# A change to a kernel

A Trainium2 kernel in raw Bass. Each change is traced through the code before it is run; then its result is given, and at the end why.

## The inputs

From the reference program:

~~~python
D_MODEL = 1024
BATCH = 1
SEQ = 512
DEPTH = 1
HEAD_DIM = 64
HEADS_PER_GROUP = 4
DILATION_GROUPS = ((128, 1), (512, 4), (2048, 16))
N_GROUPS = len(DILATION_GROUPS)
N_ATTN_HEADS = N_GROUPS * HEADS_PER_GROUP
ATTN_WIDTH = N_ATTN_HEADS * HEAD_DIM
ATTN_OUT_WIDTH = HEADS_PER_GROUP * HEAD_DIM
QUERY_BLOCK = 128
CONV_WIDTH = D_MODEL // 2
CONV_KERNEL = 31
N_BRANCHES = 2
SPLIT_POINTS = (ATTN_WIDTH, 2 * ATTN_WIDTH, 3 * ATTN_WIDTH, 3 * ATTN_WIDTH + 2 * CONV_WIDTH)
IN_COLS = 3 * ATTN_WIDTH + 2 * CONV_WIDTH + N_BRANCHES * D_MODEL
N_BUCKETS = 32
MAX_DISTANCE = 2048
N_EXPERTS = 16
N_EXPERT_GROUPS = 4
EXPERTS_PER_GROUP = N_EXPERTS // N_EXPERT_GROUPS
TOP_K = 2
D_FF_EXPERT = D_MODEL
MOE_BLOCK = 128
ALPHA = (2 * DEPTH) ** 0.25
BETA = (8 * DEPTH) ** -0.25
LN_EPS = 1e-5
kernel_name = "hybrid_dilated_attn_conformer_grouped_moe_deepnorm"
_drawn_inputs = setup_inputs
def setup_inputs(seed: int = 0) -> dict:
    key = jax.random.key(seed)
    ks = jax.random.split(key, 18)
    f32 = jnp.float32
    def nrm(k, shape, fan_in, scale=1.0):
        return jax.random.normal(k, shape, f32) * (scale * fan_in ** -0.5)
    def gain(k, shape):
        return 1.0 + 0.02 * jax.random.normal(k, shape, f32)
    def small(k, shape):
        return 0.02 * jax.random.normal(k, shape, f32)
    x = jax.random.normal(ks[0], (BATCH, SEQ, D_MODEL), f32)
    w_in = nrm(ks[1], (DEPTH, D_MODEL, IN_COLS), D_MODEL)
    w_in = w_in.at[..., 2 * ATTN_WIDTH:3 * ATTN_WIDTH].multiply(BETA)
    return {
        "x": x,
        "w_in": w_in,
        "w_attn_out": nrm(ks[2], (DEPTH, ATTN_OUT_WIDTH, D_MODEL), ATTN_OUT_WIDTH),
        "w_conv_out": nrm(ks[3], (DEPTH, CONV_WIDTH, D_MODEL), CONV_WIDTH),
        "w_o": nrm(ks[4], (DEPTH, D_MODEL, D_MODEL), D_MODEL, BETA),
        "conv_w": nrm(ks[5], (DEPTH, CONV_KERNEL, CONV_WIDTH), CONV_KERNEL),
        "conv_b": small(ks[6], (DEPTH, CONV_WIDTH)),
        "conv_ln_g": gain(ks[7], (DEPTH, CONV_WIDTH)),
        "conv_ln_b": small(ks[8], (DEPTH, CONV_WIDTH)),
        "ln_mix_g": gain(ks[9], (DEPTH, D_MODEL)),
        "ln_mix_b": small(ks[10], (DEPTH, D_MODEL)),
        "expert_w_gate_up": nrm(ks[11], (DEPTH, N_EXPERTS, D_MODEL, 2 * D_FF_EXPERT), D_MODEL, BETA),
        "expert_w_down": nrm(ks[12], (DEPTH, N_EXPERTS, D_FF_EXPERT, D_MODEL), D_FF_EXPERT, BETA),
        "ln_ffn_g": gain(ks[13], (DEPTH, D_MODEL)),
        "ln_ffn_b": small(ks[14], (DEPTH, D_MODEL)),
        "router_w": nrm(ks[15], (D_MODEL, N_EXPERTS), D_MODEL),
        "rel_bias": 0.5 * jax.random.normal(ks[16], (N_BUCKETS, N_ATTN_HEADS), f32),
    }
def setup_inputs(seed=0):
    import zlib
    import numpy as np
    out = dict(_drawn_inputs(seed))
    spreads = {}
    factors = {'conv_b': 6.404,
     'conv_ln_g': 25.363,
     'conv_ln_b': 64.631,
     'ln_ffn_g': 20.876,
     'ln_ffn_b': 21.752,
     'rel_bias': 20.761,
     'ln_mix_b': 2.702,
     'w_attn_out': 3.86}
    for name, (base, spread) in spreads.items():
        noise = np.random.default_rng([zlib.crc32(name.encode()), seed]).standard_normal(out[name].shape)
        drawn = base * np.exp(spread * noise) if base else spread * noise
        out[name] = __import__('jax').numpy.asarray(drawn.astype(out[name].dtype))
    for name, factor in factors.items():
        out[name] = (out[name] * factor).astype(out[name].dtype)
    return out
~~~

## The kernel

This version passes the check below. Parts that the changes do not touch are left out, as marked.

~~~python
from contextlib import ExitStack
import math
import numpy as np
import concourse.bass as bass
from concourse import mybir
F32 = mybir.dt.float32
F32R = mybir.dt.float32r
I32 = mybir.dt.int32
ALU = mybir.AluOpType
ACT = mybir.ActivationFunctionType
AX = mybir.AxisListType
P = 128
D = 1024
S = 512
NT = S // P
# ... lines 16 to 20 left out
GW = HPG * HD
# ... lines 22 to 27 left out
NE = 16
# ... lines 29 to 34 left out
CH = 2048
CC = CH // KT
RM, HM = 3, 2
RE = 16
AHEAD = 2
GU, DN = 8, 4
TAB = 32
MAXOV = TAB - 1 - NE
HALF = P // 2
STRIP = 32
STACK = 32 + HPG
FRONT = KT // 2
SHARE = (2, 3, 1, 1, 1, 4, 2, 6, 1, 3, 3, 3, 3, 3, 2, 2)
WIDE = 7
BY_PLACE = (0, 1, WIDE, 5, 9, 10, 11, 12, 13, 6, 14, 15, 2, 3, 4, 8)
FIXED = NE - 1
SECOND = TAB - 1
SKIP = 8 * S
STEPS = [(i, half) for i in range(FIXED) for half in ((None,) if SHARE[i] <= 3 else (0, 1))]
EXTRA = len(STEPS) - FIXED
# ... lines 55 to 65 left out
    i, half = STEPS[j]
# ... lines 67 to 74 left out
    gate, down, at = [], [], 0
    for j, (i, half) in enumerate(STEPS):
# ... lines 77 to 82 left out
GATE_AT, DOWN_AT, STATIC = chunk_places()
SPLIT = {GATE_AT[j] + c for j, (_, half) in enumerate(STEPS) if half is not None for c in range(gates(half))}
# ... lines 85 to 88 left out
    for half in range(2):
# ... lines 90 to 125 left out
    plan, at = {}, 0
# ... lines 127 to 138 left out
def build(nc, x, w_in, w_attn_out, w_conv_out, w_o, conv_w, conv_b, conv_ln_g, conv_ln_b,
# ... lines 140 to 142 left out
    with ctx:
        base = (nc.sbuf_base + 63) // 64 * 64
        KB = 1024
        def at(name, shape, dt, kb):
            return nc.alloc_sbuf_tensor_at(name, shape, dt, offset=base + int(kb * KB)).ap()
        def sem(name):
            return ctx.enter_context(nc.semaphore(name))
# ... lines 150 to 178 left out
        RAW_KB = (184.5, 160, 168.5, 176.5, 152, 40, 48, 32, 56, 72, 64, 80, 0, 8, 16, 24)
        raw_e = [at(f"raw_e{s}", [P, CH], F32, RAW_KB[s]) for s in range(RE)]
        raw_0 = at("raw_0", [P, CH], F32, 112)
        raw_1 = [at(f"raw_1{k}", [P, D], F32, (120, 148)[k]) for k in range(2)]
        xe = [at(f"xe{s}", [P, D], F32, (104, 108)[s]) for s in range(2)]
        xe2 = at("xe2", [HALF, D], F32, 112)
# ... lines 185 to 190 stand in the diff
        x1T = [at("x1T0", [P, D], F32, 128), at("x1T1", [P, D], F32, 132)]
        strip = at("strip", [P, 3, 512], F32, 136)
        hT = [at(f"hT{s}", [P, 3, 4, 2, STRIP], F32, (142, 130)[s]) for s in range(2)]
        gate_diag = at("gate_diag", [P, 2, NT, P], F32, 112)
        xt_strip = [at(f"xt_strip{s}", [P, KT * (3, 6)[s] * STRIP], F32, (145, 124)[s]) for s in range(2)]
        yt = [at(f"yt{t}", [P, 2, D], F32, (0, 8, 16, 24)[t]) for t in range(NT)]
# ... lines 197 to 199 left out
        def tiny(name, shape, dt=F32):
            n = int(np.prod(shape[1:])) * 4
            t = at(name, shape, dt, small[0])
            small[0] += (n + 31) // 32 * 32 / KB
            return t
# ... lines 205 to 207 left out
        iota = tiny("iota", [P, P])
# ... lines 209 to 211 left out
        cst = tiny("cst", [P, 112])
# ... lines 213 to 233 left out
        gwt = tiny("gwt", [P, 2, NT])
# ... lines 235 to 238 left out
        lshift = tiny("lshift", [P, NE])
        nmr = tiny("nmr", [P, NT, 1])
        warm = tiny("warm", [P, 1])
        ex = tiny("ex", [P, 8, NE])
# ... lines 243 to 257 stand in the diff
        pairs_r = at("pairs_r", [STACK, 2, P], F32R, 110)
        mxT = at("mxT", [HPG, S], F32, 118)
        assert base + small[0] * KB <= nc.sbuf_usable_end, small
        ps = ctx.enter_context(nc.psum_tensor("ps", [P, 8, S], F32)).ap()
        grow = nc.dram_tensor("grow", [HPG, NG, GTW], F32).ap()
# ... lines 263 to 269 stand in the diff
        M_USES = [len(range(SHARED[s], NM, RM)) if s in SHARED else 0 for s in range(RE)]
        front_in, front_hi, front_lo = sem("front_in"), sem("front_hi"), sem("front_lo")
        hi_ready, lo_ready = sem("hi_ready"), sem("lo_ready")
        chunk_used = sem("chunk_used")
# ... lines 274 to 280 stand in the diff
        mix_split = sem("mix_split")
        proj_done, proj_evac, pair_used = sem("proj_done"), sem("proj_evac"), sem("pair_used")
        glu_sig, glu_done = sem("glu_sig"), sem("glu_done")
        conv_op = sem("conv_op")
        att_s, s_add, s_max, att_exp, r_den, att_p = (sem(n) for n in
                                                      ("att_s", "s_add", "s_max", "att_exp", "r_den", "att_p"))
        att_t, pt_evac, att_o, o_evac = sem("att_t"), sem("pt_evac"), sem("att_o"), sem("o_evac")
        ln_den, lse_ready, lse_T, mixv, mix_exp, mix_F, mixc, aT_sum, aT_hi, aT_ready = (
            sem(n) for n in ("ln_den", "lse_ready", "lse_T", "mixv", "mix_exp", "mix_F", "mixc", "aT_sum", "aT_hi",
                             "aT_ready"))
        cT_done, cstat, cnorm, cb_T, c_silu, c_hi, c_ready = (
            sem(n) for n in ("cT_done", "cstat", "cnorm", "cb_T", "c_silu", "c_hi", "c_ready"))
        sig1, sig0 = sem("sig1"), sem("sig0")
        mcv, mga, merged_sum, m_hi, m_ready = (sem(n) for n in ("mcv", "mga", "merged_sum", "m_hi", "m_ready"))
        xr_in, wo_done, wo_used, lnv, x1_ready = (
            sem(n) for n in ("xr_in", "wo_done", "wo_used", "lnv", "x1_ready"))
        x1_T, x1T_sb, logits, rv, r_exp, sel_ready, rank_mm, tables = (
            sem(n) for n in ("x1_T", "x1T_sb", "logits", "rv", "r_exp", "sel_ready", "rank_mm", "tables"))
        newton, residual = sem("newton"), sem("residual")
        ln1_scaled, ln1_gain = sem("ln1_scaled"), sem("ln1_gain")
        rwv, rw_sum, nmr_ready = sem("rwv"), sem("rw_sum"), sem("nmr_ready")
        row_T, row_sb, x1n_out = (sem(n) for n in ("row_T", "row_sb", "x1n_out"))
        diag_ready, sum_ready, fin_last, hT_moved = (
            sem(n) for n in ("diag_ready", "sum_ready", "fin_last", "hT_moved"))
        pool_set, lnf_in = sem("pool_set"), sem("lnf_in")
        idv, sel_blk, idx_mm = (sem(n) for n in ("idv", "sel_blk", "idx_mm"))
        xe_in = [sem(f"xe_in{s}") for s in range(2)]
        xe_late, second, xe_T, xt_ready = (sem(n) for n in ("xe_late", "second", "xe_T", "xt_ready"))
        silu_done, he_ready, he_T, hT_ready = (sem(n) for n in ("silu_done", "he_ready", "he_T", "hT_ready"))
        yc_ready, ye_ready, y_late, ye_free = (sem(n) for n in ("yc_ready", "ye_ready", "y_late", "ye_free"))
        y_out = [sem(f"y_out{s}") for s in range(2)]
        slots_clear, dest_ready, slots_out, slots_in, pidx = (
            sem(n) for n in ("slots_clear", "dest_ready", "slots_out", "slots_in", "pidx"))
        steps_begun = sem("steps_begun")
        fin_s, fv, fin_ready, lgv, crstd, lrstd, frstd, csd, lsd, fsd = (
            sem(n) for n in ("fin_s", "fv", "fin_ready", "lgv", "crstd", "lrstd", "frstd", "csd", "lsd", "fsd"))
        out_st = sem("out_st")
# ... lines 318 to 345 left out
            flat = xt_strip[i % 2] if isinstance(i, int) else xt_strip[1]
            return flat[:, 0:KT * n].rearrange("p (k c) -> p k c", c=n)
        def wide_rows(i, g, o):
# ... lines 349 to 354 stand in the diff
        block = ctx.enter_context(nc.Block())
        @block.sync
        def _(sp):
            def fetch(slot, src):
                dst = raw_e[slot]
                if len(src.shape) == 3:
                    dst = dst.rearrange("p (k c) -> p k c", k=2)
                sp.dma_start(dst, src).then_inc(raw_in[slot], 16)
            def fetch_half(slot, src):
                dst = raw_e[slot].rearrange("p (k t c) -> p k t c", k=2, t=2)
                for k in range(2):
                    sp.dma_start(dst[:, k], src[:, k]).then_inc(raw_in[slot], 16)
# ... lines 367 to 375 left out
            def load(p, src):
                sp.wait_ge(chunk_used, freed_by(p) + 1)
# ... lines 378 to 381 left out
            def load_late(p, slot, src):
                sp.wait_ge(chunk_used, p - 11)
                fetch(slot, src)
            sp.dma_start(ident, c_square[0]).then_inc(sq_in, 16)
            for t in range(NT):
                sp.dma_start(xt[:, t], x_v[:, t]).then_inc(token_in[t], 16)
            for n in range(NM):
# ... lines 389 to 400 left out
                dst, src = in_tiles(raw_m[n % RM], n), mixer_source(n)
                if n == 0:
                    sp.dma_start(dst[:, 0:FRONT], src[:, 0:FRONT]).then_inc(front_in, 16)
                    dst, src = dst[:, FRONT:], src[:, FRONT:]
# ... lines 405 to 415 left out
            sp.wait_ge(wo_used, 3)
            for slot in (8, 9):
                fetch(slot, early[slot])
            sp.wait_ge(wo_done, NT)
# ... lines 420 to 423 left out
            sp.wait_ge(tables, 1)
# ... lines 425 to 434 left out
            nblk = sp.value_load(eti[0:1, TAB:TAB + 1], min_val=0, max_val=MAXOV) + NE
            with sp.Fori(FIXED, nblk) as i:
                cur = sp.value_load(eti[0:1, bass.ds(i, 1)], min_val=0, max_val=NE - 1)
                prev = sp.value_load(eti[0:1, bass.ds(i - 1, 1)], min_val=0, max_val=NE - 1)
                for c in range(GU):
                    load_late(i * 12 + LATE + c, c, gate_source(cur, None, c))
                for c in range(DN):
                    load_late(i * 12 + LATE + GU + c, GU + c, down_source(prev, c))
            final = sp.value_load(eti[0:1, bass.ds(nblk - 1, 1)], min_val=0, max_val=NE - 1)
            for c in range(DN):
                load_late(nblk * 12 - 4 + c, c, down_source(final, c))
            sp.wait_ge(chunk_used, nblk * 12 - 9)
            for j, v in enumerate((ln_ffn_g, ln_ffn_b)):
# ... lines 448 to 454 stand in the diff
            for t in range(NT):
                if t < NT - 1:
                    sp.wait_ge(fin_ready, t + 1)
                else:
                    sp.wait_ge(fin_last, 1)
                sp.dma_start(out_v[t], ot[t]).then_inc(out_st, 16)
            sp.wait_ge(out_st, 16 * NT)
# ... lines 462 to 467 stand in the diff
            pool.dma_start(cwt_rows[TAPS + 1:TAPS + 2], conv_ln_g).then_inc(cw_in, 16)
            pool.dma_start(cwt_rows[TAPS + 2:TAPS + 3], conv_ln_b).then_inc(cw_in, 16)
            pool.dma_start(btab, c_bucket).then_inc(tab_in, 16)
# ... lines 471 to 474 left out
            for g in range(NG):
                pool.dma_start(bass.AP(gtab.tensor, g * HPG * P * GTW, [[GTW, P], [P * GTW, HPG], [1, GTW]]),
                               bass.AP(grow.tensor, g * GTW, [[0, P], [NG * GTW, HPG], [1, GTW]])).then_inc(gt_out, 16)
            pool.wait_ge(gt_out, 16 * NG)
            for a in range(2):
                pool.dma_start(bm[:, a], bass.AP(gtab.tensor, a * P * GTW + P - 1,
                                                     [[GTW - 1, P], [2 * P * GTW, 2], [1, 2 * P]])
                               ).then_inc(bm_in, 16)
# ... lines 483 to 494 stand in the diff
            pool.memset(xe[1], 0.0).then_inc(pool_set, 1)
            pool.wait_ge(cleared, 2)
            pool.dma_start(slotd.rearrange("(s i) c -> s (i c)", s=P), empty).then_inc(slots_clear, 16)
# ... lines 498 to 500 left out
            def fetch_rows(dst, index, table, done):
                pool.indirect_dma_start(dst, None, table, bass.IndirectOffsetOnAxis(index, 0),
                                        bounds_check=S - 1, oob_is_err=False).then_inc(done, 16)
            def store_rows(index, src, done):
                pool.indirect_dma_start(yd, bass.IndirectOffsetOnAxis(index, 0), src, None,
                                        bounds_check=2 * S - 1, oob_is_err=False).then_inc(done, 16)
            def gather(i):
# ... lines 508 to 530 stand in the diff
            pool.wait_ge(slots_clear, 16)
            pool.wait_ge(dest_ready, 1)
            for t in range(NT):
                for k in range(2):
                    pool.indirect_dma_start(slotd, bass.IndirectOffsetOnAxis(dsti[:, k, t:t + 1], 0), rows[:, t, k], None,
                                            bounds_check=P * TAB - 1, oob_is_err=False).then_inc(slots_out, 16)
            pool.wait_ge(slots_out, 16 * 2 * NT)
            pool.dma_start(slots, slotd.rearrange("(s i) c -> s (i c)", s=P)).then_inc(slots_in, 16)
            pool.wait_ge(slots_in, 16)
            gather(2)
            for i in range(1, FIXED - 1):
                gather(i + 2)
                scatter(i - 1)
            scatter(FIXED - 2)
            pool.wait_ge(tables, 1)
            nblk = pool.value_load(eti[0:1, TAB:TAB + 1], min_val=0, max_val=MAXOV) + NE
# ... lines 547 to 553 stand in the diff
                pool.sem_inc(steps_begun, 1)
                store_rows(sidx[0:HALF], ye[0][0:HALF], y_late)
                pool.wait_ge(y_late, (i - FIXED + 2) * 16)
                pool.sem_inc(ye_free, 1)
# ... lines 558 to 570 stand in the diff
                pe.matmul(dst, a1, b1, start=first, stop=False)
                pe.matmul(dst, a2, b2, start=False, stop=False)
            def with_lo(dst, a, b, last):
                return pe.matmul(dst, a, b, start=False, stop=last)
            pe.wait_ge(pool_set, 1)
# ... lines 576 to 890 left out
            def gate_chunk(i, c, w, xt, bank):
                for g in range(strips_of(i)):
                    for s in range(4):
                        at_ = slice(s * STRIP, (s + 1) * STRIP)
# ... lines 895 to 897 left out
            def half_gate_chunk(i, c, w, xt, bank):
                for k in (2 * c, 2 * c + 1):
                    for g in range(strips_of(i)):
                        for s in range(4):
                            at_ = slice(s * STRIP, (s + 1) * STRIP)
# ... lines 903 to 907 left out
            def down_chunk(i, c, w, h):
                for g in range(strips_of(i)):
                    for k in range(2):
                        for o in range(2):
                            at_ = slice((2 * k + o) * STRIP, (2 * k + o + 1) * STRIP)
# ... lines 913 to 917 left out
            def last_down_chunk(c, w, h):
                for k in (2 * c, 2 * c + 1):
                    for g in range(SHARE[FIXED]):
                        for s in range(4):
                            at_ = slice(s * STRIP, (s + 1) * STRIP)
                            col = k % 2 * D + s * 256
                            mm = pe.matmul(ps[at_, 0, g * 256:(g + 1) * 256], h[:, g, k % 4, k // 4],
                                           w[:, col:col + 256], start=(k == 0 and g == 0), stop=(k == KT - 1),
                                           skip_group_check=True)
                mm.then_inc(chunk_used, 1)
            def half_down_chunk(i, half, c, w, h):
                for k in (2 * c, 2 * c + 1):
                    for g in range(strips_of(i)):
                        for s in range(4):
                            at_ = slice(s * STRIP, (s + 1) * STRIP)
# ... lines 933 to 995 left out
            USES = [M_USES[s] + sum(1 + (q in SPLIT) for q in range(STATIC) if ring_slot(q) == s)
                    for s in range(RE)]
            def late_gate_up(i):
                pe.wait_ge(xt_ready, i)
                pe.wait_ge(he_ready, i + EXTRA)
                for c in range(GU):
                    pe.wait_ge(raw_in[c], (i - FIXED + USES[c] + 1) * 16)
                    gate_chunk(i, c, raw_e[c], rows_of(i), gate_bank(i))
                transpose_rows(i + 1, i + EXTRA)
            def late_down(i, first, nth, h, following=None):
                pe.wait_ge(hT_ready, i + EXTRA + 1)
                pe.wait_ge(ye_ready, i)
                if following is not None:
                    pe.wait_ge(hT_moved, following - FIXED + 1)
                    pe.sem_inc(steps_begun, 1)
                for c in range(DN):
                    pe.wait_ge(raw_in[first + c], (nth + USES[first + c]) * 16)
                    last_down_chunk(c, raw_e[first + c], h)
                    if following is not None and c == DN - 2:
                        transpose_hidden(following + EXTRA, following + 1)
# ... lines 1016 to 1018 left out
                gate_up(j)
                down(j - 1)
            pe.wait_ge(tables, 1)
            nblk = pe.value_load(eti[0:1, TAB:TAB + 1], min_val=0, max_val=MAXOV) + NE
# ... lines 1023 to 1046 stand in the diff
                act.wait_ge(raw_in_m[n % RM], 16 * (n // RM + 1))
                if n == PAIR + HM:
                    act.wait_ge(pair_used, 2)
                elif HM <= n < 24 + HM:
# ... lines 1051 to 1053 left out
                act.activation(hi_m[n % HM], raw_m[n % RM], ACT.Copy).then_inc(hi_ready, 1)
            def deviation(t, wait, n, done):
                act.wait_ge(wait, n)
                act.activation(sd[:, t], mv[:, t, 1:2], ACT.Sqrt, bias=cst[:, 36:37]).then_inc(done, 1)
            act.wait_ge(sq_in, 16)
            cut_at = FRONT * CC
            for k in range(KT):
                act.wait_ge(xT_done, k + 1)
                act.activation(xh[:, k], ps[:, k], ACT.Copy).then_inc(xh_ready, 1)
                if k == 1:
                    act.wait_ge(front_in, 16)
                    act.activation(hi_m[0][:, 0:cut_at], raw_m[0][:, 0:cut_at], ACT.Copy).then_inc(front_hi, 1)
            act.wait_ge(raw_in_m[0], 16)
            act.activation(hi_m[0][:, cut_at:], raw_m[0][:, cut_at:], ACT.Copy).then_inc(hi_ready, 1)
            def evacuate(s):
# ... lines 1069 to 1075 left out
                elif s in (12, 13):
                    act.activation(vv[0][:, 2 * (s - 12):2 * (s - 12) + 2],
                                   ps[:, s % 2].rearrange("p (i c) -> p i c", i=2), ACT.Copy).then_inc(proj_evac, 1)
# ... lines 1079 to 1111 left out
            def outputs_T(u):
# ... lines 1113 to 1116 left out
                src = ps[:, 6, 0:2 * P].rearrange("p (m c) -> p m c", m=2)
                act.activation(tokens(oT[:, g], g, i), src, ACT.Copy).then_inc(o_evac, 1)
            for s in range(58):
                n, first, last = chunk_of_step(s)
# ... lines 1121 to 1209 left out
            def rows(i):
                act.wait_ge(xe_T, i)
                n = min(slots_of(i), P)
                dst = rows_of(i)
                for k in range(KT):
                    ins = act.activation(dst[:, k, 0:n], ps[:, 6 + k // 4, k % 4 * n:(k % 4 + 1) * n], ACT.Identity,
                                         scale=gb[:, 0, k:k + 1], bias=gb[:, 1, k:k + 1])
                if isinstance(i, int) and i == WIDE:
                    for k in range(KT):
                        ins = act.activation(dst[:, k, P:P + HALF], ps[:, 5, k * HALF:(k + 1) * HALF], ACT.Identity,
                                             scale=gb[:, 0, k:k + 1], bias=gb[:, 1, k:k + 1])
                ins.then_inc(xt_ready, 1)
            def output(i, used):
                n = strips_of(i)
                act.wait_ge(chunk_used, used)
                if not (isinstance(i, int) and i == 0):
                    act.wait_ge(ye_ready, i)
                if not isinstance(i, int):
                    act.wait_ge(ye_free, i - FIXED + 2)
                    for g in range(n):
                        for o in range(2):
                            ins = act.activation(ye[0][g * STRIP:(g + 1) * STRIP, o * 256:(o + 1) * 256],
                                                 ps[o * STRIP:(o + 1) * STRIP, 0, g * 256:(g + 1) * 256], ACT.Copy)
                elif n <= 3:
                    ins = act.activation(strip[0:HALF, 0:n], ps[HALF:P, 0:n], ACT.Copy)
                else:
                    act.wait_ge(y_out[i % 2], i // 2 * 16)
                    for g in range(n):
                        for o in range(2):
                            ins = act.activation(wide_rows(i, g, o),
                                                 ps[o * STRIP:(o + 1) * STRIP, g // 2, g % 2 * 256:(g % 2 + 1) * 256],
                                                 ACT.Copy)
                ins.then_inc(yc_ready, 1)
# ... lines 1243 to 1248 stand in the diff
                for k in range(KT):
                    col = k % 4 * P + k // 4 * n0
                    ins = act.activation(rows_of(0)[:, k], ps[:, 7, col:col + n0], ACT.Identity,
                                         scale=gb[:, 0, k:k + 1], bias=gb[:, 1, k:k + 1])
                    if k % 2:
                        ins.then_inc(row_sb, 1)
            picked()
            turned()
            act.activation(warm, cst[:, 36:37], ACT.Silu)
            rows(1)
            silu(0, GU)
            for j in range(1, len(STEPS)):
                i, half = STEPS[j]
                silu(j, GATE_AT[j] + gates(half))
                if half != 0:
                    rows(i + 1)
                before, part = STEPS[j - 1]
                if part != 0:
                    output(before, DOWN_AT[j - 1] + downs(part))
            act.wait_ge(tables, 1)
            nblk = act.value_load(eti[0:1, TAB:TAB + 1], min_val=0, max_val=MAXOV) + NE
            with act.Fori(FIXED, nblk) as i:
                silu(i + EXTRA, i * 12 + LATE + GU)
# ... lines 1272 to 1278 stand in the diff
                    act.wait_ge(frstd, 3 * t + 3)
                    act.wait_ge(lgv, t + 1)
                    act.activation(ot[t], ot[t], ACT.Copy, scale=rstd[:, t]).then_inc(fin_s, 1)
        @block.vector
        def _(dve):
# ... lines 1284 to 1301 left out
            def conv(ops):
                for j, k in ops:
                    t = conv_at[0]
                    w = cwt[:, j, k:k + 1]
                    src = hg[:, j, k:k + S]
                    if k == 0:
                        dve.wait_ge(glu_done, j + 1)
                        dve.wait_ge(cw_ready, 1)
                        dve.wait_ge(cleared, 1)
# ... lines 1311 to 1328 left out
            def add_bias(u):
# ... lines 1330 to 1336 left out
                dst = sc[:, u % 2, :, :, 0:w]
                bias = bm12[:, g - 1] if g else bm if w > P else bm[:, :, :, P:2 * P]
                src = ps[:, 2:4, 0:2 * w].rearrange("p a (m w) -> p a m w", m=2)
# ... lines 1340 to 1360 left out
            for s in range(59):
                n, first, last = chunk_of_step(min(s, 57))
# ... lines 1363 to 1489 left out
            def link(ins):
                rv_at[0] += 1
                ins.then_inc(rv, 1)
                dve.wait_ge(rv, rv_at[0])
# ... lines 1494 to 1496 left out
            for t in range(NT):
                dve.wait_ge(logits, t + 1)
                ins = dve.scalar_tensor_tensor(pr[:, t], ps[:, 2 * t, 0:NE], rstd[:, t, 0:1], lshift, ALU.mult, ALU.add)
# ... lines 1500 to 1536 left out
            def gate_weights():
                link(dve.tensor_tensor(c4[:, 6], c4[:, 4], c4[:, 5], ALU.add))
                link(dve.reciprocal(c4[:, 6], c4[:, 6]))
                link(dve.tensor_tensor(gwt, c4[:, 4:6], c4[:, 6:7].to_broadcast([P, 2, NT]), ALU.mult))
# ... lines 1541 to 1568 left out
            def slot_addresses():
                first, more, which = dest[:, 0], dest[:, 1], dest[:, 2]
# ... lines 1571 to 1573 left out
                link(dve.tensor_tensor(steps, past.rearrange("p t e -> p (t e)").unsqueeze(2).to_broadcast([P, NT * NE, 6]),
                                       cst[:, 89:95].unsqueeze(1).to_broadcast([P, NT * NE, 6]), ALU.is_ge))
                link(dve.tensor_reduce(which.rearrange("p t e -> p (t e)"), steps, AX.X, ALU.add))
                link(dve.scalar_tensor_tensor(more, past, float(TAB), over_t(start), ALU.mult, ALU.add))
                link(dve.scalar_tensor_tensor(more, which, float(1 - HALF * TAB), more, ALU.mult, ALU.add))
                link(dve.scalar_tensor_tensor(first, rank, float(TAB), over_t(pos), ALU.mult, ALU.add))
                link(dve.tensor_scalar(which, rank, float(P), float(SECOND - WIDE - P * TAB), ALU.is_ge, ALU.mult))
                link(dve.tensor_tensor(first, first, which, ALU.add))
                link(dve.scalar_tensor_tensor(more, more, float(FIXED), first, ALU.add, ALU.subtract))
                link(dve.scalar_tensor_tensor(more, past, 0.0, more, ALU.is_ge, ALU.mult))
                link(dve.tensor_tensor(first, first, more, ALU.add))
# ... lines 1585 to 1591 stand in the diff
                link(dve.tensor_tensor(wide, pos.unsqueeze(1).to_broadcast([P, TAB, NE]), at_, ALU.is_equal))
                link(dve.tensor_tensor(wide, wide, ids16.unsqueeze(1).to_broadcast([P, TAB, NE]), ALU.mult))
                link(dve.tensor_reduce(etf[:, 0:TAB], wide, AX.X, ALU.add))
# ... lines 1595 to 1599 left out
                link(dve.tensor_tensor(etf[:, FIXED:FIXED + NE], etf[:, FIXED:FIXED + NE], tmp, ALU.add))
                dve.tensor_copy(eti, etf).then_inc(tables, 1)
            def select(i):
                for t in range(NT):
                    ins = dve.tensor_scalar(pe_sel[:, i, t], iota, rank[:, t, i:i + 1], sel[:, t, i:i + 1],
                                            ALU.is_equal, ALU.mult)
                ins.then_inc(sel_blk, 1)
            def indices():
# ... lines 1608 to 1610 left out
                dve.tensor_scalar(idz, idf, 0.0, 8192.0, ALU.is_equal, ALU.mult).then_inc(idv, 1)
# ... lines 1612 to 1614 left out
                dve.tensor_copy(gidx, idf[:, 0:1]).then_inc(idv, 1)
            def two_banks(bank, parts=slice(0, P)):
                return ps[parts, bank:bank + 2].rearrange("p a c -> p (a c)")
            def multiply(j):
# ... lines 1619 to 1621 left out
                dve.tensor_tensor(gate, gate, ps[HALF:P, bank:bank + n], ALU.mult).then_inc(he_ready, 1)
            def hidden(j):
                n = banks_of(j)
                dve.wait_ge(he_T, j + 1)
                dst = hT[j % 2] if isinstance(j, int) else hT[1]
                dve.tensor_copy(dst[:, 0:n].rearrange("p g b h c -> p (g b h c)"), two_banks(6)[:, 0:n * 256]
                                ).then_inc(hT_ready, 1)
            def output(i, used=None):
                n = strips_of(i)
                dst = ye[i % 2] if isinstance(i, int) else ye[0]
                if isinstance(i, int):
                    dve.wait_ge(yc_ready, i + 1)
                else:
                    dve.wait_ge(chunk_used, used)
                    dve.wait_ge(ye_free, i - FIXED + 2)
                if isinstance(i, int) and i >= 2:
                    dve.wait_ge(y_out[i % 2], i // 2 * 16)
                if not isinstance(i, int):
                    for g in range(n):
                        for o in range(2, 4):
                            if g == n - 1 and o == 3:
                                dve.wait_ge(yc_ready, i + 1)
                            ins = dve.tensor_copy(ye[0][g * STRIP:(g + 1) * STRIP, o * 256:(o + 1) * 256],
                                                  ps[o * STRIP:(o + 1) * STRIP, 0, g * 256:(g + 1) * 256])
                elif n <= 3:
                    for g in range(n):
                        for o in range(2):
                            at_ = slice(o * STRIP, (o + 1) * STRIP)
                            ins = dve.tensor_tensor(dst[g * STRIP:(g + 1) * STRIP, o * 512:(o + 1) * 512],
                                                    ps[at_, g], strip[at_, g], ALU.add)
                else:
                    for g in range(n):
                        for o in range(2, 4):
                            ins = dve.tensor_copy(wide_rows(i, g, o),
                                                  ps[o * STRIP:(o + 1) * STRIP, g // 2, g % 2 * 256:(g % 2 + 1) * 256])
                ins.then_inc(ye_ready, 1)
# ... lines 1658 to 1661 left out
            def shift():
# ... lines 1663 to 1665 left out
                for t in range(NT):
                    dve.wait_ge(x1_ready, t + 1)
                    dve.tensor_scalar(x1[:, t], x1[:, t], ALPHA, None, ALU.mult).then_inc(residual, 1)
            def gate_diagonals():
                dve.wait_ge(x1_ready, NT)
                for k in range(2):
                    for t in range(NT):
                        ins = dve.tensor_scalar(gate_diag[:, k, t], ident, gwt[:, k, t:t + 1], None, ALU.mult)
                ins.then_inc(diag_ready, 1)
            select(0)
            select(1)
            counts()
# ... lines 1678 to 1685 stand in the diff
            dve.wait_ge(x1n_out, 16 * NT)
            dve.engine_nop().then_inc(hT_moved, 1)
            for j in range(1, len(STEPS)):
                multiply(j)
                hidden(j)
                before, part = STEPS[j - 1]
                if part != 0:
                    output(before)
# ... lines 1694 to 1699 left out
            nblk = dve.value_load(eti[0:1, TAB:TAB + 1], min_val=0, max_val=MAXOV) + NE
            with dve.Fori(FIXED, nblk) as i:
                multiply(i + EXTRA)
                hidden(i + EXTRA)
# ... lines 1704 to 1710 stand in the diff
                dve.tensor_tensor(ot[t], ot[t], lnf[:, 1], ALU.add).then_inc(fin_ready, 1)
            for t in range(NT):
                for half in range(2):
                    dve.wait_ge(sum_ready, 2 * t + half + 1)
                    dve.bn_stats(stats[:, t, half], ps[:, SUM_BANK[t] + half]).then_inc(fv, 1)
# ... lines 1716 to 1718 left out
                dve.scalar_tensor_tensor(ot[t], two_banks(SUM_BANK[t]), mv[:, t, 0:1], lnf[:, 0], ALU.subtract, ALU.mult
# ... lines 1720 to 1738 left out
    for place, at in enumerate(BY_PLACE):
# ... lines 1740 to 1785 left out
~~~

## The check

Each version is built for the chip and then run in the instruction-level simulator with its race detector on. The run must end, and the outputs must be finite and agree with the reference within bounds. A version can fail by a data race, a semaphore race, a deadlock, NaN or inf, wrong values, a read of memory that it has not written, or a refusal by the build. The simulator fills memory that was never written with NaN and refuses most reads of bytes that still belong to an earlier tile.

## Change 1, to the kernel above

~~~diff
--- before.py
+++ after.py
@@ -185,6 +185,9 @@
         ye2 = at("ye2", [HALF, D], F32, 112)
         ye = [at(f"ye{s}", [P, D], F32, (116, 120)[s]) for s in range(2)]
         pick = at("pick", [P, 512], F32, 192.5)
+        zeros = at("zeros", [P, 512], F32, 192.5)
+        last_pick = at("last_pick", [P, NT, P], F32, 192.5)
+        ye_last = at("ye_last", [P, 512], F32, 120)
         pe_sel = at("pe_sel", [P, 2, NT, P], F32, 128)
         wide = at("wide", [P, TAB, NE], F32, 132)
         wide2 = at("wide2", [P, TAB, NE], F32, 134)
@@ -243,15 +246,17 @@
         dest = tiny("dest", [P, 3, NT, NE])
         dst4 = tiny("dst4", [P, 2, NT])
         dsti = tiny("dsti", [P, 2, NT], I32)
-        rows = tiny("rows", [P, NT, 2, 2], I32)
+        rows = tiny("rows", [P, NT, 2, 3], I32)
         etf = tiny("etf", [P, TAB + 1])
         eti = tiny("eti", [P, TAB + 1], I32)
         idf = tiny("idf", [P, 2])
         idz = tiny("idz", [P, 2])
         gidx = tiny("gidx", [P, 1], I32)
         sidx = tiny("sidx", [P, 1], I32)
-        empty = tiny("empty", [P, 2 * TAB], I32)
-        slots = tiny("slots", [P, 2 * TAB], I32)
+        empty = tiny("empty", [P, 3 * TAB], I32)
+        slots = tiny("slots", [P, 3 * TAB], I32)
+        last_slots = tiny("last_slots", [P, 3], I32)
+        last_at = tiny("last_at", [P, NT + 2])
         rwg = tiny("rwg", [P, KT, NE])
         lsT = at("lsT", [HPG, NG, S], F32, 112)
         lsR = at("lsR", [STACK, NG, S], F32R, 104)
@@ -263,7 +268,7 @@
         gtab = nc.dram_tensor("gtab", [NG * HPG, P, GTW], F32).ap()
         x1n = nc.dram_tensor("x1n", [S, D], F32).ap()
         yd = nc.dram_tensor("yd", [2 * S, D], F32).ap()
-        slotd = nc.dram_tensor("slotd", [P * TAB, 2], I32).ap()
+        slotd = nc.dram_tensor("slotd", [P * TAB, 3], I32).ap()
         raw_in_m = [sem(f"raw_in_m{s}") for s in range(RM)]
         SHARED = {5: 1, 6: 2, 7: 0}
         raw_in = [raw_in_m[SHARED[s]] if s in SHARED else sem(f"raw_in{s}") for s in range(RE)]
@@ -274,7 +279,8 @@
         token_in = [sem(f"token_in{t}") for t in range(NT)]
         sq_in, tab_in, cw_in, ln_in, small_in = (sem(n) for n in
                                                        ("sq_in", "tab_in", "cw_in", "ln_in", "small_in"))
-        cleared, ahead_in = sem("cleared"), sem("ahead_in")
+        cleared, ahead_in, yd_clear, last_in, last_ready = (
+            sem(n) for n in ("cleared", "ahead_in", "yd_clear", "last_in", "last_ready"))
         cw_T, cw_ready = sem("cw_T"), sem("cw_ready")
         xT_done, xh_ready, xl_ready = sem("xT_done"), sem("xh_ready"), sem("xl_ready")
         gt_mm, gt_sb, grow_out, gt_out, bm_in = (sem(n) for n in ("gt_mm", "gt_sb", "grow_out", "gt_out", "bm_in"))
@@ -349,6 +355,11 @@
             tile = ye[i % 2] if g < 4 else ye2
             return tile[g % 4 * STRIP:(g % 4 + 1) * STRIP, o * 256:(o + 1) * 256]
         SUM_BANK = (2, 4, 6, 0)
+        def last_piece(g, o):
+            first = o // 2 * HALF + g * STRIP
+            dst = ye_last[first:first + STRIP, o % 2 * 256:(o % 2 + 1) * 256]
+            src = ps[o * STRIP:(o + 1) * STRIP, 0, g * 256:(g + 1) * 256]
+            return dst, src
         def landed(p):
             s = ring_slot(p)
             return 16 * (M_USES[s] + sum(1 + (q in SPLIT) for q in range(p + 1) if ring_slot(q) == s))
@@ -448,7 +459,7 @@
                 sp.dma_start(lnf[:, j], bass.AP(v.tensor, 0, [[0, P], [1, D]])).then_inc(lnf_in, 16)
             sp.wait_ge(y_out[0], FIXED // 2 * 16)
             sp.wait_ge(y_out[1], FIXED // 2 * 16)
-            sp.wait_ge(y_late, (nblk - FIXED + 1) * 16)
+            sp.wait_ge(y_late, (nblk - FIXED) * 16)
             sp.wait_ge(second, 32)
             for t in range(NT):
                 sp.dma_start(yt[t], yd_v[t]).then_inc(token_in[t], 16)
@@ -462,6 +473,7 @@
         @block.gpsimd
         def _(pool):
             pool.memset(ones, 1.0).then_inc(pool_set, 1)
+            pool.memset(zeros, 0.0).then_inc(pool_set, 1)
             pool.wait_ge(front_in, 16)
             pool.dma_start(cwt_rows[0:TAPS], conv_w[0]).then_inc(cw_in, 16)
             pool.dma_start(cwt_rows[TAPS:TAPS + 1], conv_b).then_inc(cw_in, 16)
@@ -483,12 +495,16 @@
                 for g in (1, 2):
                     pool.dma_start(bm12[:, g - 1, a], bass.AP(gtab.tensor, (HPG * g + a) * P * GTW + 2 * P - 1,
                                                              [[GTW - 1, P], [2 * P * GTW, 2], [1, P]])).then_inc(bm_in, 16)
+            pool.wait_ge(pool_set, 2)
             pool.dma_start(upper, c_square[1]).then_inc(small_in, 16)
             pool.dma_start(iota, c_square[2]).then_inc(small_in, 16)
             pool.dma_start(cst, c_square[3, :, 0:112]).then_inc(small_in, 16)
             pool.dma_start(spair, c_square[4, 0:2 * HPG, :].rearrange("(h m) c -> h m c", m=2)).then_inc(small_in, 16)
             pool.dma_start(rw, router_w.rearrange("(k p) e -> p k e", p=P)).then_inc(small_in, 16)
             pool.dma_start(gb, ln_mix_columns).then_inc(small_in, 16)
+            for t in range(2 * NT):
+                pool.dma_start(yd[t * P:(t + 1) * P].rearrange("p (h c) -> p h c", h=2),
+                               zeros.unsqueeze(1).to_broadcast([P, 2, 512])).then_inc(yd_clear, 16)
             pool.wait_ge(m_ready, KT)
             pool.dma_start(x1, x_v).then_inc(xr_in, 16)
             pool.memset(xe[0], 0.0).then_inc(pool_set, 1)
@@ -508,23 +524,24 @@
                 n = min(slots_of(i), P)
                 if i >= 3:
                     pool.wait_ge(xe_T, i - 2)
-                fetch_rows(xe[i % 2][0:n], slots[0:n, 2 * i:2 * i + 1], x1n, xe_in[i % 2])
+                fetch_rows(xe[i % 2][0:n], slots[0:n, 3 * i:3 * i + 1], x1n, xe_in[i % 2])
                 if i == WIDE:
                     pool.wait_ge(chunk_used, DOWN_AT[0] + DN)
-                    fetch_rows(xe2, slots[0:HALF, 2 * SECOND:2 * SECOND + 1], x1n, second)
+                    fetch_rows(xe2, slots[0:HALF, 3 * SECOND:3 * SECOND + 1], x1n, second)
             def scatter(i):
                 n = min(slots_of(i), P)
                 pool.wait_ge(ye_ready, i + 1)
-                store_rows(slots[0:n, 2 * i + 1:2 * i + 2], ye[i % 2][0:n], y_out[i % 2])
+                store_rows(slots[0:n, 3 * i + 1:3 * i + 2], ye[i % 2][0:n], y_out[i % 2])
                 if i == WIDE:
-                    store_rows(slots[0:HALF, 2 * SECOND + 1:2 * SECOND + 2], ye2, second)
+                    store_rows(slots[0:HALF, 3 * SECOND + 1:3 * SECOND + 2], ye2, second)
                 elif i == WIDE + 1:
                     pool.wait_ge(second, 32)
                     pool.dma_start(lnm, bass.AP(ln_mix_g.tensor, 0, [[0, P], [1, D]])).then_inc(ln_in, 16)
                 elif i == WIDE + 3:
                     pool.wait_ge(ln1_gain, NT)
                     pool.dma_start(lnm, bass.AP(ln_mix_b.tensor, 0, [[0, P], [1, D]])).then_inc(ln_in, 16)
-            pool.wait_ge(pool_set, 3)
+            pool.wait_ge(pool_set, 4)
+            pool.wait_ge(yd_clear, 16 * 2 * NT)
             pool.wait_ge(x1n_out, 16 * NT)
             pool.wait_ge(idv, 4)
             fetch_rows(xe[1], gidx, x1n, xe_in[1])
@@ -547,7 +564,7 @@
             pool.wait_ge(y_out[0], FIXED // 2 * 16)
             pool.sem_inc(ye_free, 1)
             def store_last(i, copies):
-                pool.tensor_copy(sidx[0:HALF], slots[0:HALF, bass.ds(2 * i + 1, 1)]).then_inc(pidx, 1)
+                pool.tensor_copy(sidx[0:HALF], slots[0:HALF, bass.ds(3 * i + 1, 1)]).then_inc(pidx, 1)
                 pool.wait_ge(ye_ready, i + 1)
                 pool.sem_inc(steps_begun, 1)
                 pool.wait_ge(pidx, copies)
@@ -558,13 +575,16 @@
             with pool.Fori(FIXED, nblk) as i:
                 pool.wait_ge(xe_T, i)
                 pool.sem_inc(steps_begun, 1)
-                pool.tensor_copy(gidx[0:HALF], slots[0:HALF, bass.ds(2 * i + 2, 1)]).then_inc(pidx, 1)
+                pool.tensor_copy(gidx[0:HALF], slots[0:HALF, bass.ds(3 * i + 3, 1)]).then_inc(pidx, 1)
                 pool.wait_ge(pidx, (i - FIXED) * 2 + 1)
                 pool.sem_inc(steps_begun, 1)
                 fetch_rows(xe[1][0:HALF], gidx[0:HALF], x1n, xe_late)
                 pool.sem_inc(steps_begun, 1)
                 store_last(i - 1, (i - FIXED) * 2 + 2)
-            store_last(nblk - 1, (nblk - FIXED) * 2 + 1)
+            for side in range(2):
+                pool.dma_start(last_slots[side * HALF:(side + 1) * HALF],
+                               slotd.rearrange("(s i) c -> i s c", s=P)[bass.ds(nblk - 1, 1), 0:HALF]
+                               .rearrange("a s c -> (a s) c")).then_inc(last_in, 16)
         @block.tensor
         def _(pe):
             def with_hi(dst, a1, b1, a2, b2, first):
@@ -1023,24 +1043,39 @@
             with pe.Fori(FIXED, nblk) as i:
                 late_gate_up(i)
                 late_down(i - 1, GU, i - FIXED + 1, hT[0], i)
-            late_down(nblk - 1, 0, nblk - FIXED + 1, hT[1])
-            def add_rows(t, rows, stationary, last):
-                for half in range(2):
-                    mm = pe.matmul(ps[:, SUM_BANK[t] + half], stationary, rows[:, half * 512:(half + 1) * 512],
-                                   start=False, stop=last)
-                    if last:
-                        mm.then_inc(sum_ready, 1)
-            pe.wait_ge(residual, NT)
-            pe.wait_ge(diag_ready, 1)
-            pe.wait_ge(ye_ready, nblk)
-            for t in range(NT):
+            def add_residual(t):
                 for half in range(2):
                     pe.matmul(ps[:, SUM_BANK[t] + half], ident, x1[:, t, half * 512:(half + 1) * 512],
                               start=True, stop=False)
+            pe.wait_ge(residual, NT)
+            pe.wait_ge(hT_ready, nblk + EXTRA)
+            add_residual(0)
+            for c in range(DN):
+                pe.wait_ge(raw_in[c], (nblk - FIXED + 1 + USES[c]) * 16)
+                last_down_chunk(c, raw_e[c], hT[1])
+                if c == 0:
+                    add_residual(1)
+            add_residual(2)
+            def add_rows(t, rows, stationary):
+                for half in range(2):
+                    pe.matmul(ps[:, SUM_BANK[t] + half], stationary, rows[:, half * 512:(half + 1) * 512],
+                              start=False, stop=False)
+            def add_last(t):
+                for half in range(2):
+                    at_ = slice(half * HALF, (half + 1) * HALF)
+                    pe.matmul(ps[:, SUM_BANK[t] + half], last_pick[at_, t], ye_last[at_], start=False, stop=True
+                              ).then_inc(sum_ready, 1)
+            pe.wait_ge(diag_ready, 1)
             for t in range(NT):
+                if t == NT - 1:
+                    add_residual(t)
                 pe.wait_ge(token_in[t], 32)
-                add_rows(t, yt[t][:, 0], gate_diag[:, 0, t], False)
-                add_rows(t, yt[t][:, 1], gate_diag[:, 1, t], True)
+                add_rows(t, yt[t][:, 0], gate_diag[:, 0, t])
+                add_rows(t, yt[t][:, 1], gate_diag[:, 1, t])
+                if t == 0:
+                    pe.wait_ge(last_ready, 1)
+                    pe.wait_ge(ye_ready, nblk)
+                add_last(t)
         @block.scalar
         def _(act):
             def cut(n):
@@ -1243,6 +1278,7 @@
             n0 = slots_of(0)
             def picked():
                 act.wait_ge(row_T, 1)
+                act.wait_ge(yd_clear, 16 * 2 * NT)
                 act.activation(pick, ps[:, 6], ACT.Copy).then_inc(row_sb, 1)
             def turned():
                 act.wait_ge(row_T, 2)
@@ -1272,7 +1308,13 @@
                 rows(i + 1)
                 output(i - 1, i * 12 + LATE + GU + DN)
             act.activation(warm, cst[:, 36:37], ACT.Sqrt)
-            output(nblk - 1, nblk * 12)
+            act.wait_ge(chunk_used, nblk * 12)
+            act.wait_ge(y_out[1], FIXED // 2 * 16)
+            for g in range(SHARE[FIXED]):
+                for o in (0, 2):
+                    dst, src = last_piece(g, o)
+                    ins = act.activation(dst, src, ACT.Copy)
+            ins.then_inc(yc_ready, 1)
             for t in range(NT):
                 deviation(t, fv, 3 * t + 3, fsd)
                 if t + 1 < NT:
@@ -1585,7 +1627,9 @@
                 for k, oh in enumerate((oh1, oh2)):
                     link(dve.tensor_tensor(which, oh, first, ALU.mult))
                     link(dve.tensor_reduce(dst4[:, k], which, AX.X, ALU.add))
-                link(dve.tensor_copy(rows.rearrange("p t k c -> p (t k c)"), cst[:, 72:88]))
+                link(dve.tensor_copy(rows[:, :, :, 0:2].rearrange("p t k c -> p (t k) c"),
+                                     cst[:, 72:88].rearrange("p (a c) -> p a c", c=2)))
+                link(dve.tensor_copy(rows.bitcast(F32)[:, :, :, 2], gwt.rearrange("p k t -> p t k")))
                 dve.tensor_copy(dsti, dst4).then_inc(dest_ready, 1)
             def block_table():
                 at_ = iota[:, 0:TAB].unsqueeze(2).to_broadcast([P, TAB, NE])
@@ -1678,8 +1722,8 @@
             indices()
             order_experts()
             block_table()
+            gate_weights()
             slot_addresses()
-            gate_weights()
             multiply(0)
             hidden(0)
             dve.wait_ge(row_T, 1)
@@ -1704,7 +1748,24 @@
                 output(i - 1, i * 12 + LATE + GU + DN)
                 dve.wait_ge(hT_ready, i + EXTRA + 1)
                 dve.tensor_copy(hT[0][:, 0:SHARE[FIXED]], hT[1][:, 0:SHARE[FIXED]]).then_inc(hT_moved, 1)
-            output(nblk - 1, nblk * 12)
+            dve.wait_ge(last_in, 32)
+            dve.wait_ge(yd_clear, 16 * 2 * NT)
+            link(dve.tensor_copy(last_at[:, NT:NT + 1], last_slots[:, 0:1]))
+            for t in range(NT):
+                link(dve.tensor_scalar(last_at[:, t:t + 1], last_at[:, NT:NT + 1], float(-t * P), None, ALU.add))
+            for t in range(NT):
+                ins = dve.tensor_scalar(last_pick[:, t], iota, last_at[:, t:t + 1], last_slots.bitcast(F32)[:, 2:3],
+                                        ALU.is_equal, ALU.mult)
+            ins.then_inc(last_ready, 1)
+            dve.wait_ge(chunk_used, nblk * 12)
+            dve.wait_ge(y_out[1], FIXED // 2 * 16)
+            for g in range(SHARE[FIXED]):
+                for o in (1, 3):
+                    if g == SHARE[FIXED] - 1 and o == 3:
+                        dve.wait_ge(yc_ready, nblk)
+                    dst, src = last_piece(g, o)
+                    ins = dve.tensor_copy(dst, src)
+            ins.then_inc(ye_ready, 1)
             dve.wait_ge(lnf_in, 32)
             def add_shift(t):
                 dve.wait_ge(fin_s, t + 1)
~~~

### Trace

1. The diff in order.
 - New views `zeros` and `last_pick` share 192.5 KB with `pick`. `ye_last` is 2 KB at 120, over `ye[1]`.
 - `rows`, `empty`, `slots` and `slotd` grow from two to three words per entry. `last_slots` and `last_at` are new.
 - Semaphores `yd_clear`, `last_in`, `last_ready` are new, as is helper `last_piece` (bank 0).
 - SP waits for one fewer `y_late`.
 - GpSimd zeroes `zeros`, fills `yd`, waits for `pool_set` 4, uses stride-3 slot columns, and replaces the final store by two loads into `last_slots`.
 - TensorE replaces the final `late_down` by inline chunks mixed with `add_residual`, and adds `add_last`.
 - ScalarE gates `pick` on `yd_clear` and writes half of `ye_last`.
 - VectorE writes the gate into `rows`, moves `gate_weights()` forward, builds `last_pick`, and writes the other half of `ye_last`.

2. Slot columns. Block i uses words 3i (row), 3i+1 (destination) and 3i+2 (gate). The loop gather for block i+1 reads 3i+3, and `store_last(i)` reads 3i+1. `SECOND = 31` gives 93 and 94, inside 96. The three-word record is written from `rows[:, t, k]`. `gate_weights()` now precedes `slot_addresses()`, so `gwt` exists before the bitcast copy, and `link` waits for it. This closes.

3. Does `zeros` survive until the fills have read it? `pool.wait_ge(pool_set, 2)` precedes the fills. Eight DMAs raise `yd_clear` to 128. ScalarE waits for 128 before writing `pick`, and the scatters follow a wait for 128 on the Pool queue. `last_pick` is written after the same wait and, through `last_in`, well after TensorE's transposes of `pick`. Closed by `act.wait_ge(yd_clear, 16 * 2 * NT)`.

4. Store counts. `scatter` runs for 0 to 13, seven even and seven odd, so `y_out[1]` ends at 112 = `FIXED // 2 * 16`. The loop stores blocks 14 to nblk-2, which is nblk-15 stores. For nblk = 16 that is one store, `y_late` 16, equal to the new SP wait. The last block never reaches `yd`, and those rows hold zero from the fill. `ye_last` is written after `y_out[1]` reaches 112, so the old tenant's store has landed.

5. Shape of the last contribution. With `SHARE[FIXED] = 2`, g is 0 or 1. `last_piece` places o = 0,1 on partitions 0-63 and o = 2,3 on 64-127, with columns `o % 2 * 256`. `last_slots` holds the 64 slots twice, so `last_pick[at_, t]` and `ye_last[at_]` share partitions, and half 0 or 1 is the matching 512 output columns. ScalarE writes o = 0,2 and VectorE o = 1,3, which covers everything. The VectorE wait `yc_ready, nblk` before its last copy makes `ye_ready` nblk cover both engines. The arithmetic is sound.

6. Removed waits. The old final call was `late_down(nblk - 1, 0, ...)`. Its waits ahead of the chunks were `hT_ready, nblk + EXTRA` and `ye_ready, nblk - 1`. The inline form keeps `pe.wait_ge(hT_ready, nblk + EXTRA)` and adds `residual, NT`, but no `ye_ready, nblk - 1` stands before `last_down_chunk`. The `ye_ready, nblk` wait comes later, at t = 0 of the sum. Does something else protect bank 0?

7. Who reads bank 0? `last_down_chunk` writes `ps[at_, 0, ...]` with `start=(k == 0 and g == 0)` on all four strips. For a late block `output` reads `ps[o * STRIP:..., 0, ...]`, ScalarE for o = 0,1 and VectorE for o = 2,3. These reads of block nblk-2 must end before block nblk-1 overwrites the bank.

8. Trace with nblk = 16, whose only loop trip is i = 15. TensorE runs `late_down(14, 8, 1, hT[0], 15)`, transposing hidden block 15 just before chunk c = 6 finishes its turn and then running c = 7. VectorE runs `multiply(15 + EXTRA)`, then `hidden(15 + EXTRA)`, which raises `hT_ready` to 16 + EXTRA, and only after that `output(14, ...)`. So `hT_ready` 16 + EXTRA is reached before the VectorE reads of bank 0. ScalarE's `output(14)` follows `rows(16)`, also without any increment that the new TensorE code awaits.

9. Can the weight loads order it? Slot c for the final down waits for `chunk_used` at nblk*12-15+c, i.e. 177 to 184 for nblk = 16. `output(14)` itself starts only at the chunk count where block 14's down finishes. The final block has 8 chunks ending at 192, so that count is 184. The load of c = 0 needs only 177, which precedes the output's start. Even the load of c = 7 needs only TensorE progress, never `ye_ready`.

10. Can `hT_moved` order it? In trip 15 TensorE waits for `hT_moved` 1, given by the `engine_nop` ahead of the loop. In a middle trip i it needs i-14, given by the move in trip i-1, after `output(i-2)`. For the last trip that covers block nblk-3 only. `residual` is finished long before. `add_residual(0)` touches banks 2 and 3 and delays the chunks without ordering them.

11. Therefore TensorE chunk 0 of block nblk-1 and the two engines' copies of block nblk-2 are unordered on one bank and the same partitions. The Trainium skill's PSUM page says the hardware does not arbitrate: a TensorE write against another engine's read in one bank and quadrant is a collision, and colliding reads return wrong data. Both output copies also wait for `ye_free`, which can depend on a prior store, so their start can be late.

12. Remaining places. `add_residual(1)` uses banks 4,5 and `add_residual(2)` banks 6,7. The awaited `hT_ready` covers VectorE's gate and hidden reads. The argument `following + 1` of `transpose_hidden` suggests a wait on ScalarE's `rows`, but its body is left out. `add_residual(3)` on banks 0,1 follows `ye_ready, nblk`, so it closes. The new waits form no cycle: `last_in` depends only on completed Pool work, and VectorE reaches it after its loop.

13. Forecast: the values and counts otherwise fit together. The missing order on bank 0 between the last down projection and the previous block's evacuation exists for every nblk, so the race detector should report a data race first. Corrupted output would be a consequence of it.

Verdict before the run: it fails with a data race (chance of passing: 6 in 100).

### Result

The version failed with a data race.

~~~text
PsumBankConflict: PSUM bank conflict (core 0): DVE READ(ps) and the earlier PE WRITE(ps) both use PSUM bank 0, partitions 64-95, and nothing orders them: the earlier instruction is PE instruction #4500 and engine DVE is only synchronized with PE instructions through #4491.
Prior Instruction I-7054 :  PE Matmult out=[dt.float32@ps_set+262400:[[4096, 32], [1, 256]]] in=[dt.float32@raw_e0_84_set+512:[[2048, 128], [1, 256]], dt.float32@hT1_120_set+256:[[768, 128], [1, 32]]] start_tensor_calc=False stop_tensor_calc=False tile_size=(128, 32) tile_position=(0, 64) 
Current Instruction I-9049 : DVE TensorCopy wait:S[ye_free]>=R[DVE_tmp_9046] out=[dt.float32@ye0_107_set+512:[[1024, 32], [1, 256]]] in=[dt.float32@ps_set+262144:[[4096, 32], [1, 256]]] 
~~~

## Trying a fix

Step 11 found this: PE #4500, a `last_down_chunk` write from `raw_e0` and `hT1`, meets the DVE read into `ye0` on bank 0, partitions 64-95; DVE is synchronized only through #4491. The dropped wait for `ye_ready` at `nblk - 1` must return before the inline chunks.

~~~diff
--- before.py
+++ after.py
@@ -1051,4 +1051,5 @@
             pe.wait_ge(hT_ready, nblk + EXTRA)
             add_residual(0)
+            pe.wait_ge(ye_ready, nblk - 1)
             for c in range(DN):
                 pe.wait_ge(raw_in[c], (nblk - FIXED + 1 + USES[c]) * 16)
~~~

VectorE raises `ye_ready` to `nblk - 1` after its bank 0 copies of block `nblk - 2`, and its last copy waits for ScalarE's `yc_ready`. The wait therefore covers both readers before the first new write. That output needs no final chunk, so no cycle arises, and `add_residual(0)` stays ahead on banks 2 and 3. The main risk is a second fault hidden behind this one, likely in the left-out `transpose_hidden` or the words of `empty`. Chance of passing: 82 in 100.

The patched version passed the check.

The run confirms that the restored wait closes the reported conflict with every check left on; the patched version was not run on a chip. The patch cures the fault and adds no more order than the old `late_down` call had. It gives up only the overlap of the inline chunks, and of what TensorE does after them, with the copies of block `nblk - 2`; `add_residual(0)` still stands ahead of the wait. The run showed no fault in the two places that the forecast marked as likely risks.

## Why change 1 failed

The rule is that TensorE may write a PSUM bank again, in a given quadrant of 32 partitions, only after the other engines have finished their reads of the old block in that bank and quadrant. Before the change the helper's `pe.wait_ge(ye_ready, i)` supplied that order, with i = nblk - 1.

A chip could be harmed: by the Trainium skill's page "PSUM — Partial Sum Buffer", such accesses, when they overlap in time, raise an error and mostly return wrong read data.

The trace in hindsight. The forecast was right, with the real cause. Steps 6 to 8 decided it: the lost `ye_ready` wait, and `hidden` before `output`.

Step 8 is false in "chunk c = 6" and "c = 7": `GU, DN = 8, 4`, so the transpose follows c = 2 and c = 3 ends the block.

Step 9 is false in "177 to 184", "8 chunks ending at 192, so that count is 184" and "load of c = 7": the loads wait for 177 to 180, the final block has 4 chunks, and the count before it is 188. Its conclusion stands, since no load waits for `ye_ready`.

Step 12 left the body of `transpose_hidden` open; the message shows that nothing in it ordered the reported pair, and the patched version passed without touching it.

To carry over. When a helper call is replaced by an inline copy of its loop, list every wait of the helper and, for each one dropped, check that a wait which is kept or added ahead of the loop is met only after every access that the dropped wait ordered ahead of the loop and that still conflicts with it, here both engines' reads of the PSUM bank that the loop overwrites.
